# A change to a kernel

A Trainium2 kernel in raw Bass. Each change is traced through the code before it is run; then its result is given, and at the end why.

## The inputs

From the reference program:

~~~python
D_MODEL = 1024
BATCH = 1
SEQ = 256
DEPTH = 2
N_HEADS = 16
HEAD_DIM = D_MODEL // N_HEADS
Q_CHUNK = 64
NEG_INF = -1e30
LN_EPS = 1e-5
MOBA_BLOCK = 256
MOBA_TOPK = 3
NSA_KV_HEADS = 4
NSA_GROUP = N_HEADS // NSA_KV_HEADS
CMP_LEN = 32
CMP_STRIDE = 16
CMP_HIDDEN = 256
SLC_BLOCK = 64
SLC_TOPN = 16
SLC_LOCAL = 2
WINDOW = 512
REL_BUCKETS = 32
REL_MAX_DIST = 128
N_EXPERTS = 32
N_GROUPS = 8
EXPERTS_PER_GROUP = N_EXPERTS // N_GROUPS
TOP_K = 2
D_EXPERT = 512
MOE_BLOCK = 128
N_MOBA_LAYERS = (DEPTH + 1) // 2
N_NSA_LAYERS = DEPTH // 2
DEEPNORM_ALPHA = (2 * DEPTH) ** 0.25
DEEPNORM_BETA = (8 * DEPTH) ** -0.25
kernel_name = 'moba_nsa_deepnorm_grouped_moe'
_drawn_inputs = setup_inputs
def setup_inputs(seed: int = 0) -> dict:
    key = jax.random.key(seed)
    ks = jax.random.split(key, 20)
    nrm = lambda k, shape, s: jax.random.normal(k, shape, jnp.float32) * s
    HD = N_HEADS * HEAD_DIM
    d_in_nsa = HD + 6 * NSA_KV_HEADS * HEAD_DIM + 3 * N_HEADS
    return dict(
        x=nrm(ks[0], (BATCH, SEQ, D_MODEL), 1.0),
        rel_bias=nrm(ks[1], (REL_BUCKETS, N_HEADS), 0.5),
        router_w=nrm(ks[2], (D_MODEL, N_EXPERTS), D_MODEL ** -0.5),
        router_b=nrm(ks[3], (N_EXPERTS,), 0.01),
        ln_g=1.0 + nrm(ks[4], (DEPTH, 2, D_MODEL), 0.05),
        ln_b=nrm(ks[5], (DEPTH, 2, D_MODEL), 0.05),
        moba_w_in=nrm(ks[6], (N_MOBA_LAYERS, D_MODEL, 3 * HD), D_MODEL ** -0.5),
        moba_w_out=nrm(ks[7], (N_MOBA_LAYERS, HD, D_MODEL), DEEPNORM_BETA * HD ** -0.5),
        nsa_w_in=nrm(ks[8], (N_NSA_LAYERS, D_MODEL, d_in_nsa), D_MODEL ** -0.5),
        nsa_w_out=nrm(ks[9], (N_NSA_LAYERS, HD, D_MODEL), DEEPNORM_BETA * HD ** -0.5),
        nsa_pos_k=nrm(ks[10], (N_NSA_LAYERS, CMP_LEN, HEAD_DIM), 0.1),
        nsa_pos_v=nrm(ks[11], (N_NSA_LAYERS, CMP_LEN, HEAD_DIM), 0.1),
        nsa_ck_w1=nrm(ks[12], (N_NSA_LAYERS, CMP_LEN * HEAD_DIM, CMP_HIDDEN), (CMP_LEN * HEAD_DIM) ** -0.5),
        nsa_ck_w2=nrm(ks[13], (N_NSA_LAYERS, CMP_HIDDEN, HEAD_DIM), CMP_HIDDEN ** -0.5),
        nsa_cv_w1=nrm(ks[14], (N_NSA_LAYERS, CMP_LEN * HEAD_DIM, CMP_HIDDEN), (CMP_LEN * HEAD_DIM) ** -0.5),
        nsa_cv_w2=nrm(ks[15], (N_NSA_LAYERS, CMP_HIDDEN, HEAD_DIM), CMP_HIDDEN ** -0.5),
        moe_w_gate=nrm(ks[16], (DEPTH, N_EXPERTS, D_MODEL, D_EXPERT), D_MODEL ** -0.5),
        moe_w_up=nrm(ks[17], (DEPTH, N_EXPERTS, D_MODEL, D_EXPERT), D_MODEL ** -0.5),
        moe_w_down=nrm(ks[18], (DEPTH, N_EXPERTS, D_EXPERT, D_MODEL), DEEPNORM_BETA * D_EXPERT ** -0.5),
    )
def setup_inputs(seed=0):
    import zlib
    import numpy as np
    out = dict(_drawn_inputs(seed))
    spreads = {}
    factors = {'nsa_pos_k': 25.074, 'nsa_pos_v': 2.732}
    for name, (base, spread) in spreads.items():
        noise = np.random.default_rng([zlib.crc32(name.encode()), seed]).standard_normal(out[name].shape)
        drawn = base * np.exp(spread * noise) if base else spread * noise
        out[name] = __import__('jax').numpy.asarray(drawn.astype(out[name].dtype))
    for name, factor in factors.items():
        out[name] = (out[name] * factor).astype(out[name].dtype)
    return out
~~~

## The kernel

This version passes the check below. Parts that the changes do not touch are left out, as marked.

~~~python
from contextlib import ExitStack
import numpy as np
import concourse.bass as bass
from concourse import mybir
F32 = mybir.dt.float32
I32 = mybir.dt.int32
U32 = mybir.dt.uint32
ALU = mybir.AluOpType
ACT = mybir.ActivationFunctionType
AX = mybir.AxisListType.X
P = 128
D = 1024
SEQ = 256
NT = SEQ // P
KT = D // P
HEADS, DH = 16, 64
KV = 4
GROUP = HEADS // KV
# ... lines 19 to 21 left out
N_CMP = (SEQ - CMP_LEN) // CMP_STRIDE + 1
CMP_ROWS = 64
E, EG, NG = 32, 4, 8
# ... lines 25 to 40 left out
def t5_buckets(n):
    exact = BUCKETS // 2
    nf = np.maximum(n, 1).astype(np.float32)
    large = exact + (np.log(nf / np.float32(exact)) / np.float32(np.log(MAX_DIST / exact))
                     * (BUCKETS - exact)).astype(np.int32)
    return np.where(n < exact, n, np.minimum(large, BUCKETS - 1))
def shape_tables():
    p = np.arange(P)
    cols = {}
    cols["ident"] = np.eye(P)
    cols["upto"] = (p[:, None] <= p[None, :]).astype(float)
    cols["ones"] = np.ones((P, P))
    cols["slot2"] = np.tile(np.arange(P), (P, 1))
    e = np.arange(E)
    cols["count_unit"] = np.tile(np.where(e < FIXED, 0, E), (P, 1))
    cols["expert"] = np.tile(e, (P, 1))
    cols["least_cap"] = np.tile(np.where(e < FIXED, CAP_WIDE, CAP_NARROW), (P, 1))
    cols["first8"] = np.tile(NG - np.arange(NG), (P, 1))
    q = np.arange(NT)[None, :, None] * P + p[:, None, None]
    seen = np.arange(16)[None, None, :] * CMP_STRIDE + CMP_LEN - 1 <= q
    cols["seen"] = seen.reshape(P, -1)
    cols["unseen"] = np.where(seen, 0.0, NEG).reshape(P, -1)
    dist = np.arange(BIAS_W) - (P - 1)
    hot = np.zeros((P, BIAS_W))
    hot[t5_buckets(np.maximum(dist, 0)), np.arange(BIAS_W)] = dist >= 0
    hot[BUCKETS] = dist < 0
    cols["bucket"] = hot
    at, place = 0, {}
    for name, c in cols.items():
        place[name] = (at, at + c.shape[1])
        at += c.shape[1]
    return np.ascontiguousarray(np.concatenate(list(cols.values()), 1), dtype=np.float32), place
def after(eng, sem, value):
    if not isinstance(value, int) or value > 0:
        eng.wait_ge(sem, value)
def build(nc, x_in, rel_bias, router_w, router_b, ln_g, ln_b, moba_w_in, moba_w_out, nsa_w_in, nsa_w_out,
# ... lines 77 to 79 left out
    with ctx:
        def sb(name, shape, dt=F32):
            return ctx.enter_context(nc.sbuf_tensor(name, shape, dt))
        def sem(name):
            return ctx.enter_context(nc.semaphore(name))
        def sem2(name):
            return [sem(f"{name}_{l}") for l in range(LAYERS)]
        ring = sb("ring", [P, NSLOT, SLOT])
        xs = sb("xs", [P, NT, D])
        acc = sb("acc", [P, NT, D])
        norm_w = sb("norm_w", [P, 2, D])
        bias = sb("bias", [P, HEADS, SEQ])
        xT = sb("xT", [P, KT, SEQ])
        work = sb("work", [P, 4 * 2048])
        tab = sb("tab", [P, place["bucket"][0]])
# ... lines 95 to 100 stand in the diff
        logit_bias = sb("logit_bias", [P, E])
        norm_cols = sb("norm_cols", [P, 2, LAYERS, KT])
        pos_cols = sb("pos_cols", [P, 2, 16])
        nsa_area = sb("nsa_area", [P, SLOT // 2])
        gate_w = nsa_area[:, 0:464]
        cmp_w2 = nsa_area[:, 464:720].rearrange("p (b f d) -> p b f d", b=2, f=2)
        pos_rows = nsa_area[0:16, 720:976].rearrange("p (b n) -> p b n", b=2)
# ... lines 108 to 111 left out
        gates = nsa_area[:, 1824:1920].rearrange("p (t n) -> p t n", t=NT)
        norm_rows = nsa_area[:, 976:1488]
        cmp_max = sb("cmp_max", [P, NT, HEADS])
        cmp_sum = sb("cmp_sum", [P, NT, HEADS])
# ... lines 116 to 134 left out
        bank = [ctx.enter_context(nc.psum_tensor(f"bank{i}", [P, 512], F32)) for i in range(8)]
        dist_dram = nc.dram_tensor("dist_rows", [HEADS, BIAS_W], F32)
        bucket_rows = acc[0:BUCKETS + 1, 0, 0:BIAS_W]
        dist_row = acc[0:HEADS, 1, 0:BIAS_W]
        def table(name, n=P):
            a, b = place[name]
            return tab[0:n, a:b]
        ident = table("ident")
# ... lines 143 to 146 left out
        qT = work[:, 0:2048].rearrange("p (m q) -> p m q", q=SEQ)
        kT = work[:, 2048:4096].rearrange("p (m q) -> p m q", q=SEQ)
        v_tok = work[:, 4096:6144].rearrange("p (k n) -> p k n", k=NT)
        oT = work[:, 6144:8192].rearrange("p (m q) -> p m q", q=SEQ)
# ... lines 151 to 179 left out
        def cols(w, c):
# ... lines 181 to 251 left out
        loaded = [sem(f"loaded{s}") for s in range(NSLOT + 4)]
        x_loaded, first_loaded = [sem(f"x_loaded{tt}") for tt in range(NT)], [sem(f"first_loaded{k}") for k in range(2)]
        ident_loaded, tables_loaded, small_loaded = sem("ident_loaded"), sem("tables_loaded"), sem("small_loaded")
        norm_loaded = sem("norm_loaded")
        nsa_loaded = sem("nsa_loaded")
        rows_loaded, row_psum, row_copied = sem("rows_loaded"), sem("row_psum"), sem("row_copied")
        order_ready, ordered_ready, xsP_ready = sem("order_ready"), sem2("ordered_ready"), sem("xsP_ready")
        bias_reloaded = sem("bias_reloaded")
        rel_loaded = sem("rel_loaded")
        dist_ready, dist_copied, dist_stored, bias_loaded = (
            sem("dist_ready"), sem("dist_copied"), sem("dist_stored"), sem("bias_loaded"))
        xT_ready, xT_copied = sem("xT_ready"), sem("xT_copied")
        FIRST_BANKS, FIRST_PARTS = (4, 2), ((0, 3), (3, KT))
        proj_ready, proj_dve, proj_act = sem2("proj_ready"), sem2("proj_dve"), sem2("proj_act")
        scores_ready, scores_read = sem2("scores_ready"), sem2("scores_read")
        max_ready, exp_ready, scale_ready, probs_dve, probs_pool = (
            sem2("max_ready"), sem2("exp_ready"), sem2("scale_ready"), sem2("probs_dve"), sem2("probs_pool"))
        probsT_ready, probsT_dve, probsT_act = sem2("probsT_ready"), sem2("probsT_dve"), sem2("probsT_act")
        pv_done, o_copied = sem2("pv_done"), sem2("o_copied")
        mix_ready, mix_added = sem("mix_ready"), sem("mix_added")
# ... lines 272 to 278 stand in the diff
        chidT_psum, chidT_ready = sem("chidT_psum"), sem("chidT_ready")
        ckv_psum, ckv_ready = sem("ckv_psum"), sem("ckv_ready")
        cs_ready, cs_centred, cs_exp, cp_ready = sem("cs_ready"), sem("cs_centred"), sem("cs_exp"), sem("cp_ready")
        csT_psum, csT_dve, csT_act = sem("csT_psum"), sem("csT_dve"), sem("csT_act")
        cpT_psum, cpT_dve, cpT_act = sem("cpT_psum"), sem("cpT_dve"), sem("cpT_act")
        logits_ready, logits_shifted, logits_exp = sem("logits_ready"), sem("logits_shifted"), sem("logits_exp")
        router_sums, router_psum, router_ready = sem("router_sums"), sem("router_psum"), sem("router_ready")
        chosen_ready, ranks_ready, flag_ready = sem("chosen_ready"), sem("ranks_ready"), sem("flag_ready")
# ... lines 287 to 295 left out
        spread_ready, acc_added, acc_started = sem2("spread_ready"), sem2("acc_added"), sem("acc_started")
        dve_chain = sem("dve_chain")
# ... lines 298 to 300 left out
        stored = sem("stored")
# ... lines 302 to 373 left out
        def _(sp):
# ... lines 375 to 423 left out
            def load_spare(l, j, half):
                kind, e = PAIR_USES[j]
                s = slot_no(ring_use["pair", l, 1, j])
                at = slice(half * KT // 2, (half + 1) * KT // 2)
                sp.dma_start(spare_parts[s][half].rearrange("p (t n) -> p t n", t=KT // 2),
                             weights_of(l, kind, 2 + e)[:, at, :]).then_inc(loaded[s], 16)
# ... lines 430 to 485 left out
        def _(pool):
# ... lines 487 to 500 left out
            def load_nsa():
                pool.wait_ge(down_done[0], downs_through(PAIRS - 1))
                nc.gpsimd.memset(gate_w[:, KT * 3 * HEADS:], 0.0).then_inc(pads_ready, 1)
                pool.dma_start(gate_w[:, 0:KT * 3 * HEADS].rearrange("p (t n) -> p t n", t=KT),
# ... lines 505 to 519 left out
            def scale_probs(l):
                for s in range(len(job_pairs[l])):
                    pool.wait_ge(scale_ready[l], s + 1)
                    pr = probs[:, 2 * (s % 3) + 1, 0:P]
                    nc.gpsimd.tensor_scalar(pr, pr, job_scale[:, s % 3, 1, 0:1], None, ALU.mult).then_inc(probs_pool[l], 1)
            def order_columns(l):
                pool.wait_ge(order_ready, 4 * (l + 1))
                for at in range(FIXED, E):
                    n = sorted_at(at // 2) + at % 2
                    e = pool.value_load(order[0:1, n:n + 1], min_val=0, max_val=E - 1)
                    nc.gpsimd.tensor_copy(ordered[:, :, :, at:at + 1],
# ... lines 531 to 544 left out
        def _(pe):
            mm, tr = nc.tensor.matmul, nc.tensor.transpose
# ... lines 547 to 549 left out
            def transpose_x(n, tt, of=xs):
                after(pe, xT_copied, 2 * (NT * n + tt))
                for half in range(2):
                    for t in range(4):
                        last = tr(bank[4 + half][:, t * P:(t + 1) * P], of[:, tt, 4 * half + t::KT], ident)
                    last.then_inc(xT_ready, 1)
            def xT_here(n, tt):
                pe.wait_ge(xT_copied, 2 * (NT * n + tt + 1))
            def normed(l, n, tt):
                k = norm_tiles(l, n, tt)
# ... lines 560 to 567 stand in the diff
                                  start=(t == 0), stop=(t == KT - 1))
                return last
            def project_tok(l, g, w, tt, width=512):
                proj_bank_free(l, g)
                for t in range(KT):
                    last = mm(bank[g % 2][:, 0:width], xT[:, t, tt * P:(tt + 1) * P], w[:, t, 0:width],
                              start=(t == 0), stop=(t == KT - 1))
                return last
            def tile_cols(m):
                return lambda w, t: w[:, t, m * P:(m + 1) * P]
            def attention(l, job, project, compressed=None, transpose_cmp=None):
                n_steps = len(job_pairs[l])
                for s in range(n_steps + 3):
                    if s < n_steps:
# ... lines 582 to 586 left out
                        for a in range(2):
                            mm(bank[2 + a][:, 0:P], both[a]["q"][:, 0:P], both[a]["k"][:, 0:P], start=True, stop=True)
                        for a in range(2):
                            last = mm(bank[2 + a][:, P:3 * P], both[a]["q"][:, P:SEQ], both[a]["k"], start=True, stop=True)
# ... lines 591 to 600 left out
                    if 0 <= s - 2 < n_steps:
# ... lines 602 to 609 left out
                        for a in range(2):
                            for b in range(3):
                                last = tr(bank[4 + a][:, b * P:(b + 1) * P], probs[:, 2 * (j % 3) + a, b * P:(b + 1) * P], ident)
                        last.then_inc(probsT_ready[l], 1)
                    if 0 <= s - 3:
# ... lines 615 to 622 left out
                        elif j == first_window_job:
                            pe.wait_ge(proj_dve[l], 6)
                        ps = [bank[6 + m % 2][DH * a:DH * a + DH, :] for a in range(2)]
                        pt = [probsT[:, 2 * (j % 2) + a, :] for a in range(2)]
                        for a in range(2):
                            mm(ps[a][:, 0:SEQ], both[a]["v"](0), pt[a][:, 0:SEQ], start=br == 0, stop=False)
# ... lines 629 to 639 left out
            def out_piece(l, m):
                if m % 4 == 0:
                    arrived(l, out_uses[l] + m // 4)
                if m == 0:
                    pe.wait_ge(proj_dve[l], 6)
# ... lines 645 to 664 left out
            def sum_router(l, b):
                pe.wait_ge(router_sums, l + 1)
                mm(bank[b][:, 0:2 * E], table("ones"), router_red, start=True, stop=True).then_inc(router_psum, 1)
            def spread_row(l, r):
                if r == 0:
                    pe.wait_ge(rows_loaded, 32 * (l + 1))
                at = slice(32 * r, 32 * r + 1)
                mm(bank[2][:, :], table("ones")[at, :], norm_rows[at, :], start=True, stop=True).then_inc(row_psum, 1)
# ... lines 673 to 676 left out
            def route_tokens(l):
# ... lines 678 to 696 left out
                mm(bank[7][:, E:2 * E], table("ones"), chosen[:, 0, :], start=False, stop=True).then_inc(ranks_ready, 1)
                mm(bank[4][:, 0:E], table("ones"), chosen[:, 0, :], start=True, stop=False)
                mm(bank[4][:, 0:E], table("ones"), chosen[:, 1, :], start=False, stop=True).then_inc(ranks_ready, 1)
# ... lines 700 to 738 left out
            def gate_up(l, i):
                at, cap = slots_of(i)
# ... lines 741 to 762 left out
            def transpose_hidden(l, i):
# ... lines 764 to 768 left out
                else:
                    for m in range(FT):
                        for half in range(2):
                            at = slice(64 * half, 64 * half + 64)
# ... lines 773 to 819 left out
            def spread(l, i):
# ... lines 821 to 825 left out
                for k, b in enumerate(SPREAD_BANKS if i < PAIRS - 1 else LAST_BANKS):
                    tt, n = divmod(k, 2)
                    if i in WIDE_PAIRS:
                        mm(bank[b][:, :], picksT(i)[:, tt, :], y_slot[:, n * 512:(n + 1) * 512], start=True, stop=True).then_inc(spread_ready[l], 1)
# ... lines 830 to 879 left out
            def overflow(l):
                with pe.If(flag[l] > 0):
                    pe.wait_ge(acc_added[l], 4 * PAIRS)
                    tr(bank[6][:, 0:P], ident, ident).then_inc(ov_pe[l], 1)
                    with pe.Fori(0, E) as e:
                        pe.wait_ge(ov_loaded[l], 48 * e + 48)
                        for r in range(2):
# ... lines 887 to 925 left out
                            tr(bank[6][:, 0:P], ident, ident).then_inc(ov_pe[l], 1)
# ... lines 927 to 929 left out
            for tt in range(NT):
                pe.wait_ge(x_loaded[tt], 16)
                for half in range(2):
                    for t in range(4):
                        last = tr(bank[FIRST_BANKS[tt] + half][:, t * P:(t + 1) * P], xs[:, tt, 4 * half + t::KT], ident)
                    last.then_inc(xT_ready, 1)
            xT_here(0, NT - 1)
            def moba_group(g):
# ... lines 938 to 940 left out
                if u % 3 < 2:
                    last = project_T(0, g, slot8(u), [tile_cols(2 * part), tile_cols(2 * part + 1)])
# ... lines 943 to 945 left out
            def first_groups():
                w = slot8(0)
                def part(m, t):
                    return mm(bank[m // 2][:, (m % 2) * SEQ:(m % 2 + 1) * SEQ], tile_cols(m)(w, t), xT[:, t, :],
# ... lines 950 to 964 left out
            mm(bank[6][0:HEADS, 0:BIAS_W], rel_w[:, :], bucket_rows, start=True, stop=True).then_inc(dist_ready, 1)
# ... lines 966 to 968 left out
            def moba_job(h, br):
                if h == 0:
                    pe.wait_ge(proj_dve[0], 3)
                    pe.wait_ge(proj_act[0], 3)
                if h == 8:
                    pe.wait_ge(proj_dve[0], 6)
# ... lines 975 to 980 left out
            experts(0)
            overflow(0)
            def nsa_slot(view, n):
                return view(ring_use["fixed", 1, n, 0])
            def nsa_group(g, half=False):
                if g == 2:
# ... lines 987 to 996 stand in the diff
                part = k % 2
                use = {0: 0, 1: 1, 2: 2, 3: 5, 4: 6}[k // 2]
# ... lines 999 to 1006 stand in the diff
                    if half or g == 8:
                        proj_bank_free(1, g)
                    for tt in ((0,) if half else (1,) if g == 10 else range(NT)):
                        for t in range(KT):
                            last = mm(bank[g % 2][:, tt * 256:(tt + 1) * 256], xT[:, t, tt * P:(tt + 1) * P], w[:, t, 256:512],
                                      start=(t == 0), stop=(t == KT - 1))
                    if half:
                        return
                last.then_inc(proj_ready[1], 1)
            def first_tiles(tt, g):
                w = nsa_slot(slot8, 0)
                for n in range(2):
                    for t in range(KT):
                        last = mm(bank[g][:, n * SEQ + tt * P:n * SEQ + (tt + 1) * P], tile_cols(2 * g + n)(w, t),
                                  xT[:, t, tt * P:(tt + 1) * P], start=(t == 0), stop=(t == KT - 1))
# ... lines 1022 to 1027 left out
            normed(0, 1, 1)
            transpose_x(2, 1)
            first_tiles(0, 1)
            xT_here(2, 1)
            for g in range(2):
                first_tiles(1, g).then_inc(proj_ready[1], 1)
            nsa_group(2)
# ... lines 1035 to 1042 stand in the diff
            pe.wait_ge(pads_ready, 4)
            for lp in range(16):
                for b in range(2):
                    last = mm(bank[2][CMP_ROWS * b:CMP_ROWS * (b + 1), 0:CMP_HID], cmp_in[:, b, lp, :], nsa_slot(slot16, 3 + b)[:, lp, :],
                              start=(lp == 0), stop=(lp == 15))
            last.then_inc(chid_psum, 1)
            nsa_group(5)
            pe.wait_ge(chid_ready, 1)
            for f in range(2):
                last = tr(bank[3][:, f * P:(f + 1) * P], cmp_hid[:, f * P:(f + 1) * P], ident)
            last.then_inc(chidT_psum, 1)
            nsa_group(6)
            pe.wait_ge(chidT_ready, 1)
            for f in range(2):
                for hp in (0, DH):
                    mm(bank[4][hp:hp + DH, 0:P], cmp_w2[:, 0, f, :], cmp_hidT[:, f, :], start=(f == 0), stop=(f == 1))
            for hkv in range(KV):
                at = CMP_ROWS + hkv * N_CMP
                for f in range(2):
                    for g in range(GROUP):
                        last = mm(bank[5][32 * g:32 * g + N_CMP, hkv * DH:(hkv + 1) * DH],
                                  cmp_hidT[:, f, at:at + N_CMP], cmp_w2[:, 1, f, :], start=(f == 0), stop=(f == 1))
            last.then_inc(ckv_psum, 1)
            nsa_group(7)
            pe.wait_ge(ckv_ready, 1 + GROUP)
            pe.wait_ge(proj_dve[1], 4)
            pe.wait_ge(proj_act[1], 3)
            for hkv in range(KV):
                for g in range(GROUP):
                    half = slice(DH * (g % 2), DH * (g % 2) + DH)
                    last = mm(bank[2 + hkv // 2][32 * g:32 * g + 32, hkv % 2 * SEQ:(hkv % 2 + 1) * SEQ],
# ... lines 1074 to 1076 left out
            nsa_group(8)
            pe.wait_ge(csT_dve, 1)
            pe.wait_ge(csT_act, 1)
            for tt in range(NT):
                for hkv in range(KV):
                    at = hkv % 2 * SEQ + tt * P
                    last = tr(bank[6 + tt][:, hkv * P:(hkv + 1) * P], cmp_sT[:, hkv // 2, at:at + P], ident)
            last.then_inc(cs_ready, 1)
            def transpose_cmp():
                pe.wait_ge(cp_ready, 1)
                for b in range(2):
                    for tt in range(NT):
                        for g in (2 * b, 2 * b + 1):
                            last = tr(bank[4 + b][:, (g % 2) * SEQ + tt * P:(g % 2) * SEQ + (tt + 1) * P],
                                      cmp_p[:, tt, 4 * g:4 * g + 4, :].rearrange("p h n -> p (h n)"), ident)
                    last.then_inc(cpT_psum, 1)
            pe.wait_ge(proj_dve[1], 5)
# ... lines 1094 to 1099 left out
            def compressed(h, ps):
                hkv, g = divmod(h, GROUP)
                at = slice(32 * g, 32 * g + N_CMP)
                return mm(ps, cmp_val[at, hkv, :], cmp_pT[at, hkv, :], start=False, stop=True)
            attention(1, nsa_job, nsa_group, compressed, transpose_cmp)
# ... lines 1105 to 1109 left out
        def _(dve):
            v = nc.vector
            links = [0]
            def link(ins):
                links[0] += 1
                ins.then_inc(dve_chain, 1)
                dve.wait_ge(dve_chain, links[0])
            def softmax_steps(l, scale):
# ... lines 1118 to 1130 left out
                for s in range(n_steps + 4):
                    if s < n_steps:
# ... lines 1133 to 1135 left out
                        for a in range(2):
                            for tt, (x, y) in enumerate(((0, P), (P, 3 * P))):
                                last = v.tensor_tensor_reduce(
                                    out=probs[:, 2 * (s % 3) + a, x:y], in0=bank[2 + a][:, x:y], in1=bias_for(2 * m + a, tt),
                                    scale=1.0, scalar=-3e38, op0=ALU.add, op1=ALU.max, accum_out=job_max[:, s % 3, a, tt:tt + 1])
# ... lines 1141 to 1145 left out
                    if s >= 4 and ends_heads(l, s - 4):
                        m = job_pairs[l][s - 4][0]
                        dve.wait_ge(pv_done[l], s - 3)
                        v.tensor_copy(oT[:, m, :], bank[6 + m % 2][:, 0:SEQ]).then_inc(o_copied[l], 1)
# ... lines 1150 to 1164 left out
            def add_piece(l, tt, n):
                dve.wait_ge(mix_ready, 4 * l + (1 if tt == 0 else 3 + n))
                part = slice(n * 512, (n + 1) * 512)
                v.scalar_tensor_tensor(acc[:, tt, part], xs[:, tt, part], ALPHA, bank[2 * tt + n][:, :], ALU.mult, ALU.add).then_inc(mix_added, 1)
            def count_half(tt, n):
                return v.bn_stats(stats[:, tt, 6 * n:6 * n + 6], acc[:, tt, n * 512:(n + 1) * 512])
            def variance(tt):
                link(v.bn_aggr(moments[:, tt, :], stats[:, tt, :]))
                v.tensor_scalar(rstd[:, tt:tt + 1], moments[:, tt, 1:2], EPS, None, ALU.add).then_inc(var_ready, 1)
            def fold_router(l):
# ... lines 1175 to 1182 left out
                v.tensor_reduce(router_red[:, 0:E], over_t(router_t), AX, ALU.add).then_inc(router_sums, 1)
            def centre_router(l, b):
                dve.wait_ge(router_psum, l + 1)
                v.tensor_tensor(logit_bias[:, :], router_bias[:, :], bank[b][:, E:2 * E], ALU.add)
                v.scalar_tensor_tensor(router_t, bank[b][:, 0:E].unsqueeze(1).to_broadcast([P, KT, E]), -1.0 / D, router_t,
                                       ALU.mult, ALU.add).then_inc(router_ready, 1)
            def norm_tile(l, n, tt):
# ... lines 1190 to 1194 left out
                v.scalar_tensor_tensor(xs[:, tt, :], xs[:, tt, :], rstd[:, tt:tt + 1], norm_w[:, 1, :], ALU.mult, ALU.add).then_inc(normed_tiles, 1)
# ... lines 1196 to 1278 left out
            def experts(l):
# ... lines 1280 to 1284 left out
                def add(i):
                    after(dve, acc_added[l], 4 * i)
                    for k, b in enumerate((4, 0, 1, 7)):
# ... lines 1288 to 1290 left out
                        v.tensor_tensor(c, c, bank[b][:, :], ALU.add).then_inc(acc_added[l], 1)
# ... lines 1292 to 1299 left out
                def weigh(i):
                    at, cap = slots_of(i)
# ... lines 1302 to 1356 left out
            def overflow(l):
                with dve.If(flag[l] > 0):
# ... lines 1359 to 1363 left out
                    with dve.Fori(0, E) as e:
                        for r in range(2):
# ... lines 1366 to 1369 left out
                            v.scalar_tensor_tensor(route[:, 6, :, :], slot_of, -float(P * r + 1), expert_cap[:, :].unsqueeze(1).to_broadcast([P, NT, E]),
                                                   ALU.add, ALU.subtract).then_inc(ov_dve[l], 1)
# ... lines 1372 to 1400 left out
            def expert_norm(l):
                for tt in range(NT):
# ... lines 1403 to 1408 left out
                    else:
                        dve.wait_ge(act_stats, ACT_STATS * (l + 1))
                        v.scalar_tensor_tensor(rstd[:, 1:2], squares[:, 0:1], EPS, squares[:, 1:2], ALU.add, ALU.add).then_inc(var_ready, 1)
                    k = norm_tiles(l, 1, tt)
                    dve.wait_ge(row_copied, len(ROW_PAIRS) * (l + 1))
                    for n in range(2):
                        part = slice(n * 512, (n + 1) * 512)
                        v.scalar_tensor_tensor(acc[:, tt, part], bank[LAST_BANKS[2 * tt + n]][:, :],
                                               neg_mean[:, 2:3] if tt else moments[:, tt, 0:1],
                                               norm_w[:, 0, part], ALU.add if tt else ALU.subtract, ALU.mult)
                    dve.wait_ge(std_ready, k)
                    link(v.reciprocal(rstd[:, tt:tt + 1], rstd[:, tt:tt + 1]))
                    for part in last_parts(l, tt):
                        v.scalar_tensor_tensor(xs[:, tt, part], acc[:, tt, part], rstd[:, tt:tt + 1], norm_w[:, 1, part],
                                               ALU.mult, ALU.add).then_inc(normed_tiles, 1)
            for tt in range(NT):
                dve.wait_ge(xT_ready, 2 * tt + 2)
                v.tensor_copy(xT[:, 4:8, tt * P:(tt + 1) * P],
                              bank[FIRST_BANKS[tt] + 1][:, :].rearrange("p (t q) -> p t q", q=P)).then_inc(xT_copied, 1)
            def moba_copy(g):
# ... lines 1429 to 1437 left out
                ins.then_inc(proj_dve[0], 1)
            moba_copy(0)
            dve.wait_ge(dist_ready, 1)
            v.tensor_copy(dist_row, bank[6][0:HEADS, 0:BIAS_W]).then_inc(dist_copied, 1)
# ... lines 1442 to 1452 left out
            def nsa_copy(g):
                dve.wait_ge(proj_ready[1], g + 1)
                if g == 0:
                    ins = copy_cmp_in(v.tensor_copy, 0, bank[0])
                elif g < 7:
                    c = g // 2 - 2
                    ins = v.tensor_scalar(qT[:, 4 * c + 2:4 * c + 4, :].rearrange("p m q -> p (m q)"), bank[0][:, :], DH ** -0.5, None, ALU.mult)
                else:
# ... lines 1461 to 1477 stand in the diff
            v.tensor_copy(cmp_keyT[:, :], bank[4][:, 0:80]).then_inc(ckv_ready, 1)
            for g in range(GROUP):
                at = slice(32 * g, 32 * g + N_CMP)
                v.tensor_copy(cmp_val[at, :, :].rearrange("p h d -> p (h d)"), bank[5][at, 0:KV * DH]).then_inc(ckv_ready, 1)
            v.memset(cmp_p, 0.0).then_inc(cs_centred, 1)
            dve.wait_ge(csT_psum, 1)
# ... lines 1484 to 1488 left out
            for tt in range(NT):
                unseen = table("unseen")[:, 16 * tt:16 * tt + N_CMP].unsqueeze(1).to_broadcast([P, HEADS, N_CMP])
                link(v.tensor_tensor(cp[:, tt, :, :], bank[6 + tt][:, :].rearrange("p (h n) -> p h n", n=32)[:, :, 0:N_CMP], unseen, ALU.add))
            link(v.tensor_reduce(cmp_max[:, :, :], cp, AX, ALU.max))
            v.tensor_tensor(cp, cp, cmp_max[:, :, :].unsqueeze(3).to_broadcast([P, NT, HEADS, N_CMP]), ALU.subtract).then_inc(cs_centred, 1)
            dve.wait_ge(cs_exp, 1)
            link(v.tensor_reduce(cmp_sum[:, :, :], cp, AX, ALU.add))
            link(v.reciprocal(cmp_sum[:, :, :], cmp_sum[:, :, :]))
            gate3 = gates[:, :, :].rearrange("p t (h b) -> p t h b", b=3)
            link(v.tensor_tensor(cmp_sum[:, :, :], cmp_sum[:, :, :], gate3[:, :, :, 0], ALU.mult))
            for tt in range(NT):
                seen_tt = table("seen")[:, 16 * tt:16 * tt + N_CMP].unsqueeze(1).to_broadcast([P, HEADS, N_CMP])
                link(v.tensor_tensor(cp[:, tt, :, :], cp[:, tt, :, :], seen_tt, ALU.mult))
            v.tensor_tensor(cp, cp, cmp_sum[:, :, :].unsqueeze(3).to_broadcast([P, NT, HEADS, N_CMP]), ALU.mult).then_inc(cp_ready, 1)
# ... lines 1503 to 1510 left out
        def _(act):
            s_ = nc.scalar
            act.dma_start(tab[:, 0:P], tables[:, 0:P]).then_inc(ident_loaded, 16)
            def xT_copy(n, tt):
                for half in range(2):
                    act.wait_ge(xT_ready, 2 * (NT * n + tt) + half + 1)
                    s_.copy(xT[:, 4 * half:4 * half + 4, tt * P:(tt + 1) * P],
                            bank[4 + half][:, :].rearrange("p (t q) -> p t q", q=P)).then_inc(xT_copied, 1)
            def softmax_steps(l):
                n_steps = len(job_pairs[l])
                for s in range(n_steps + 2):
                    if ("cmp", 0) in beside[l].get(s, []):
                        act.wait_ge(cpT_psum, 2)
                        s_.copy(cmp_pT[:, 2:4, :].rearrange("p g q -> p (g q)"), bank[5][:, :]).then_inc(cpT_act, 1)
                    if s < n_steps:
                        act.wait_ge(max_ready[l], s + 1)
                        for a in range(2):
                            for tt, (x, y) in enumerate(((0, P), (P, 3 * P))):
                                pr = probs[:, 2 * (s % 3) + a, x:y]
                                last = s_.activation(pr, pr, ACT.Exp, bias=job_max[:, s % 3, a, tt:tt + 1],
# ... lines 1531 to 1535 left out
                    if s >= 2:
# ... lines 1537 to 1539 left out
                        s_.copy(probsT[:, 2 * (j % 2) + 1, :], bank[5][:, 0:3 * P]).then_inc(probsT_act[l], 1)
# ... lines 1541 to 1546 left out
            def squares_of_tile(l):
                act.wait_ge(act_stats, ACT_STATS * l + 2)
                s_.activation(neg_mean[:, 2:3], neg_mean[:, 0:1], ACT.Identity, bias=neg_mean[:, 1:2]).then_inc(act_stats, 1)
                act.wait_ge(act_stats, ACT_STATS * l + 3)
                s_.mul(neg_mean[:, 3:4], neg_mean[:, 2:3], D ** -0.5).then_inc(act_stats, 1)
# ... lines 1552 to 1555 left out
            def norm(l, n):
                for tt in range(NT):
# ... lines 1558 to 1564 left out
                    s_.activation(rstd[:, tt:tt + 1], rstd[:, tt:tt + 1], ACT.Sqrt).then_inc(std_ready, 1)
                    if n == 0 and tt == 0:
                        xT_copy(2 * l + 1, tt)
                        act.wait_ge(normed_tiles, norm_tiles(l, n, tt))
                        s_.copy(xsP[:, tt, :, :], xs[:, tt, :].rearrange("p (d t) -> p t d", t=KT)).then_inc(xsP_ready, 1)
# ... lines 1570 to 1572 left out
            def route_tokens(l):
                act.wait_ge(logits_shifted, l + 1)
                s_.activation(route[:, 0, :, :], route[:, 0, :, :], ACT.Exp).then_inc(logits_exp, 1)
                tt = NT - 1
                act.wait_ge(normed_tiles, norm_tiles(l, 0, tt))
                s_.copy(xsP[:, tt, :, :], xs[:, tt, :].rearrange("p (d t) -> p t d", t=KT)).then_inc(xsP_ready, 1)
                act.wait_ge(xsP_ready, NT * (l + 1))
                s_.mul(total[:, :, :].rearrange("p t d -> p (t d)"), xs[:, :, :].rearrange("p t d -> p (t d)"), ALPHA).then_inc(acc_started, 1)
            def experts(l):
                def gated(i):
# ... lines 1583 to 1585 left out
                    s_.activation(silu[:, 0:n], bank[2][:, 0:n], ACT.Silu).then_inc(silu_ready[l], 1)
                def copy_hidT(i):
                    n = FF if i in WIDE_PAIRS else FF // 2
                    act.wait_ge(hidT_psum[l], i + 1)
                    s_.copy(hidT.rearrange("p m s -> p (m s)")[:, 0:n], bank[4][:, 0:n]).then_inc(hidT_ready[l], 1)
# ... lines 1591 to 1595 left out
                def copy_pickwT(i):
# ... lines 1597 to 1599 left out
                    s_.copy(picksT(i).rearrange("p t q -> p (t q)"), bank[3][:, 0:SEQ]).then_inc(pickwT_ready[l], 1)
                def copy_y(i):
                    act.wait_ge(down_done[l], downs_through(i))
                    after(act, spread_ready[l], 4 * i)
                    if i in WIDE_PAIRS:
                        s_.copy(y_slot[:, 512:1024], bank[6][:, :]).then_inc(y_act[l], 1)
                    else:
                        s_.copy(y_slot[:, 0:512], bank[5][:, :]).then_inc(y_act[l], 1)
                copy_xg(0, 0)
                copy_xg(0, 1)
                for i in range(PAIRS):
# ... lines 1611 to 1632 left out
                    if i in ROW_PAIRS:
                        r = ROW_PAIRS.index(i)
                        act.wait_ge(row_psum, len(ROW_PAIRS) * l + r + 1)
                        s_.copy(norm_w[:, r // 2, r % 2 * 512:(r % 2 + 1) * 512], bank[2][:, :]).then_inc(row_copied, 1)
# ... lines 1637 to 1640 left out
            def overflow(l):
                with act.If(flag[l] > 0):
                    with act.Fori(0, E) as e:
                        for r in range(2):
                            k = e * 12 + 6 * r + 1
                            act.wait_ge(ov_pe[l], k + 1)
                            s_.copy(pick_wT.rearrange("p t q -> p (t q)"), bank[2][:, 0:SEQ]).then_inc(ov_act[l], 1)
                            act.wait_ge(ov_pe[l], k + 2)
                            s_.activation(silu, bank[2][:, :], ACT.Silu).then_inc(ov_silu[l], 1)
                            act.wait_ge(ov_pe[l], k + 4)
                            s_.copy(y_slot[:, 0:512], bank[6][:, :])
                            s_.copy(y_slot[:, 512:1024], bank[7][:, :]).then_inc(ov_act[l], 1)
# ... lines 1653 to 1655 left out
            for tt in range(NT):
                act.wait_ge(xT_ready, 2 * tt + 1)
                s_.copy(xT[:, 0:4, tt * P:(tt + 1) * P],
# ... lines 1659 to 1661 left out
            def moba_copy(g):
# ... lines 1663 to 1665 left out
                if u % 3 == 0:
                    ins = s_.mul(qT[:, 4 * hh + 2:4 * hh + 4, :].rearrange("p m q -> p (m q)"), bank[1][:, :], DH ** -0.5)
                elif u % 3 == 1:
                    ins = s_.copy(kT[:, 4 * hh + 2:4 * hh + 4, :].rearrange("p m q -> p (m q)"), bank[1][:, :])
                else:
                    ins = s_.copy(v_tok[:, 1, hh * 512:(hh + 1) * 512], bank[1][:, :])
                ins.then_inc(proj_act[0], 1)
            for g in (1, 3, 5):
                moba_copy(g)
            softmax_steps(0)
            norm(0, 0)
            route_tokens(0)
            experts(0)
            overflow(0)
            norm(0, 1)
# ... lines 1681 to 1688 stand in the diff
                    c = (g - 3) // 2
                    last = s_.mul(qT[:, 4 * c:4 * c + 2, :].rearrange("p m q -> p (m q)"), bank[1][:, :], DH ** -0.5)
                else:
                    for dst in (0, DH):
                        for a in range(2):
                            last = s_.copy(nsa_kT[dst:dst + DH, (g - 7) // 2, 2 * a:2 * a + 2, :].rearrange("p j q -> p (j q)"),
# ... lines 1695 to 1700 stand in the diff
            act.wait_ge(chidT_psum, 1)
            s_.copy(cmp_hidT[:, :, :].rearrange("p f n -> p (f n)"), bank[3][:, 0:CMP_HID]).then_inc(chidT_ready, 1)
            nsa_copy(7)
            act.wait_ge(csT_psum, 1)
            s_.copy(cmp_sT[:, 1, :], bank[3][:, :]).then_inc(csT_act, 1)
            act.wait_ge(cs_centred, 2)
            cp = cmp_p[:, :, :, 0:N_CMP].rearrange("p t h n -> p (t h) n")
            s_.activation(cp, cp, ACT.Exp).then_inc(cs_exp, 1)
# ... lines 1709 to 1716 left out
def kernel(**inputs):
# ... lines 1718 to 1721 left out
    for name in _INS:
        a = np.ascontiguousarray(inputs[name])
# ... lines 1724 to 1728 left out
    out = nc.dram_tensor("out", (1, SEQ, D), F32, kind="ExternalOutput").ap()
    build(nc, *args, place, out)
    return run_bass_kernel_spmd(nc, [arrays], core_ids=[0]).results[0]["out"]
~~~

## The check

Each version is built for the chip and then run in the instruction-level simulator with its race detector on. The run must end, and the outputs must be finite and agree with the reference within bounds. A version can fail by a data race, a semaphore race, a deadlock, NaN or inf, wrong values, a read of memory that it has not written, or a refusal by the build. The simulator fills memory that was never written with NaN and refuses most reads of bytes that still belong to an earlier tile. The race detector takes semaphore waits and drains, with what follows from them, as order. Queue order serves between TensorE's matmuls and transposes, except in the row-tile case below; on another engine it does not order a compute instruction's write after an earlier compute instruction's read, whatever the distance. It also counts as data races, when nothing orders them, two engines on one PSUM bank and 32-partition quadrant, reads included; two matmuls from different row tiles of one tiling mode into one bank and quadrant; and two Pool instructions in which different Q7 cores both read or both write the same 16 partitions, the cores being counted from each operand's start partition. A wait on an engine's compute instruction covers its earlier compute instructions. Most reads of SBUF or PSUM bytes last written under another tensor's name are refused, padding included.

## Change 1, to the kernel above

~~~diff
--- before.py
+++ after.py
@@ -95,6 +95,7 @@
         softmax_area = sb("softmax_area", [P, SLOT])
         probs = softmax_area[:, 0:18 * P].rearrange("p (j k) -> p j k", k=3 * P)
         probsT = softmax_area[:, 18 * P:30 * P].rearrange("p (j k) -> p j k", k=3 * P)
+        gate_halves = probs[:, 0, 0:SEQ]
         rel_w = sb("rel_w", [BUCKETS + 1, HEADS])
         router = sb("router", [P, (KT - 1) * E + P])
         router_bias = sb("router_bias", [P, E])
@@ -272,7 +273,7 @@
         var_ready, std_ready, normed_tiles = sem("var_ready"), sem("std_ready"), sem("normed_tiles")
         act_stats = sem("act_stats")
         pads_ready = sem("pads_ready")
-        gate_ready, gate_exp, gates_ready = sem("gate_ready"), sem("gate_exp"), sem("gates_ready")
+        gate_copied, gate_exp, gate_tokens = sem("gate_copied"), sem("gate_exp"), sem("gate_tokens")
         cpos_ready = sem("cpos_ready")
         cin_ready = sem("cin_ready")
         chid_psum, chid_ready = sem("chid_psum"), sem("chid_ready")
@@ -560,8 +561,9 @@
                 pe.wait_ge(normed_tiles, k)
             def proj_bank_free(l, g):
                 after(pe, proj_dve[l] if g % 2 == 0 else proj_act[l], g // 2)
-            def project_T(l, g, w, lhs_cols):
-                proj_bank_free(l, g)
+            def project_T(l, g, w, lhs_cols, free=False):
+                if not free:
+                    proj_bank_free(l, g)
                 for n, pick_cols in enumerate(lhs_cols):
                     for t in range(KT):
                         last = mm(bank[g % 2][:, n * SEQ:(n + 1) * SEQ], pick_cols(w, t), xT[:, t, :],
@@ -987,10 +989,10 @@
                     proj_bank_free(1, g)
                     pe.wait_ge(nsa_loaded, NSA_LOADS)
                     pe.wait_ge(pads_ready, 3)
-                    for tt in range(NT):
-                        for t in range(KT):
-                            last = mm(bank[0][:, tt * P:(tt + 1) * P], xT[:, t, tt * P:(tt + 1) * P],
-                                      gate_w[:, t * 3 * HEADS:t * 3 * HEADS + P], start=(t == 0), stop=(t == KT - 1))
+                    for t in range(KT):
+                        at = 64 * (t % 2)
+                        last = mm(bank[0][at:at + 3 * HEADS, 0:SEQ], gate_w[:, t * 3 * HEADS:(t + 1) * 3 * HEADS], xT[:, t, :],
+                                  start=(t < 2), stop=(t >= KT - 2))
                     last.then_inc(proj_ready[1], 1)
                     return
                 k = g if g < 2 else g - 1
@@ -999,8 +1001,10 @@
                 if part == 0:
                     arrived(1, use)
                 w = nsa_slot(slot8, use)
+                if g == 4:
+                    pe.wait_ge(gate_copied, 2)
                 if g < 7:
-                    last = project_T(1, g, w, [tile_cols(2 * part), tile_cols(2 * part + 1)])
+                    last = project_T(1, g, w, [tile_cols(2 * part), tile_cols(2 * part + 1)], free=(g == 4))
                 elif part == 0:
                     last = project_T(1, g, w, [tile_cols(0), tile_cols(1)])
                 else:
@@ -1035,8 +1039,14 @@
             for b in range(2):
                 last = tr(bank[6][:, b * 16:(b + 1) * 16], pos_rows[:, b, :], ident[0:16, 0:16])
             last.then_inc(cpos_ready, 1)
-            for g in (3, 4):
-                nsa_group(g)
+            nsa_group(3)
+            pe.wait_ge(gate_copied, 2)
+            for tt in range(NT):
+                for at in (0, 64):
+                    last = mm(bank[6][:, 64 + 3 * HEADS * tt:64 + 3 * HEADS * (tt + 1)], gate_halves[at:at + 3 * HEADS, tt * P:(tt + 1) * P],
+                              ident[at:at + 3 * HEADS, at:at + 3 * HEADS], start=(at == 0), stop=(at == 64))
+            last.then_inc(gate_tokens, 1)
+            nsa_group(4)
             for b in range(2):
                 arrived(1, 3 + b)
             pe.wait_ge(cin_ready, 1)
@@ -1461,17 +1471,17 @@
                     ins = v.tensor_copy(nsa_v[:, (g - 8) // 2, :, :].rearrange("p k n -> p (k n)"), bank[0][:, :])
                 ins.then_inc(proj_dve[1], 1)
             nsa_copy(0)
-            dve.wait_ge(gate_exp, 1)
-            link(v.tensor_scalar(gates[:, :, :], gates[:, :, :], 1.0, None, ALU.add))
-            v.reciprocal(gates[:, :, :], gates[:, :, :]).then_inc(proj_dve[1], 1)
             dve.wait_ge(cpos_ready, 1)
             link(v.tensor_copy(pos_cols[:, :, :].rearrange("p b l -> p (b l)"), bank[6][:, 0:32]))
-            dve.wait_ge(proj_dve[1], 2)
+            dve.wait_ge(proj_dve[1], 1)
             dve.wait_ge(proj_act[1], 1)
             cin = cmp_in[:, :, :, 0:KV * N_CMP]
             for b in range(2):
                 last = v.tensor_tensor(cin[:, b, :, :], cin[:, b, :, :], pos_cols[:, b, :].unsqueeze(2).to_broadcast([P, 16, KV * N_CMP]), ALU.add)
             last.then_inc(cin_ready, 1)
+            dve.wait_ge(gate_exp, 1)
+            link(v.tensor_scalar(gates[:, :, :], gates[:, :, :], 1.0, None, ALU.add))
+            v.reciprocal(gates[:, :, :], gates[:, :, :]).then_inc(proj_dve[1], 1)
             nsa_copy(4)
             nsa_copy(6)
             dve.wait_ge(ckv_psum, 1)
@@ -1681,8 +1691,8 @@
             act.wait_ge(proj_ready[1], 2)
             copy_cmp_in(s_.copy, 1, bank[1]).then_inc(proj_act[1], 1)
             act.wait_ge(proj_ready[1], 3)
-            s_.activation(gates[:, :, :], bank[0][:, 0:NT * P].rearrange("p (t n) -> p t n", n=P)[:, :, 0:3 * HEADS],
-                          ACT.Exp, scale=-1.0).then_inc(gate_exp, 1)
+            for at in (0, 64):
+                s_.copy(gate_halves[at:at + 3 * HEADS, :], bank[0][at:at + 3 * HEADS, 0:SEQ]).then_inc(gate_copied, 1)
             def nsa_copy(g):
                 act.wait_ge(proj_ready[1], g + 1)
                 if g < 7:
@@ -1695,6 +1705,9 @@
                                            bank[1][DH * a:DH * a + DH, :])
                 last.then_inc(proj_act[1], 1)
             nsa_copy(3)
+            act.wait_ge(gate_tokens, 1)
+            s_.activation(gates[:, :, :], bank[6][:, 64:64 + NT * 3 * HEADS].rearrange("p (t n) -> p t n", n=3 * HEADS),
+                          ACT.Exp, scale=-1.0).then_inc(gate_exp, 1)
             act.wait_ge(chid_psum, 1)
             s_.activation(cmp_hid[:, :], bank[2][:, 0:CMP_HID], ACT.Gelu_apprx_tanh).then_inc(chid_ready, 1)
             nsa_copy(5)
~~~

### Trace

1. Hunks in order.
   - `gate_halves = probs[:, 0, 0:SEQ]` is a new view of `softmax_area`, columns 0..255.
   - The semaphores `gate_ready` and `gates_ready` go; `gate_copied` and `gate_tokens` come; `gate_exp` stays.
   - `project_T` gains `free`, which skips `proj_bank_free`.
   - PE group 2 now writes `bank[0][at:at+48, 0:256]` for at 0 and 64, with the gate weights stationary.
   - Group 4 waits `gate_copied >= 2` in place of the bank wait.
   - After group 3, PE runs four matmuls into `bank[6][:, 64:160]`, then increments `gate_tokens`.
   - DVE moves the two gate instructions behind the `cin_ready` block, and its wait on `proj_dve[1]` drops from 2 to 1.
   - ACT copies two halves of bank 0 into `gate_halves`, and later reads bank 6 for the Exp.

2. Group 2 accumulation. For t=0, at=0 and `start` is true; for t=1, at=64 and `start` is true. For t=2..5 neither flag is set. For t=6 (at=0) and t=7 (at=64) `stop` is true. Does the second `start` wipe the first group? The outputs are partitions 0..47 (quadrants 0 and 1) and 64..111 (quadrants 2 and 3). By the Trainium skill's PSUM page, a first matmul clears bits only over the bank and the quadrants written, so the two groups stay apart. The even t sum lies in one half and the odd t sum in the other. The contraction is 128 rows for all eight, so there is one row tile. Shapes: stationary [128, 48], moving [128, 256], output [48, 256]. The arithmetic holds.

3. ACT copies. `act.wait_ge(proj_ready[1], 3)` covers both halves, since matmuls complete in program order. ACT reads 48 partitions from 0 and 48 from 64 and writes the same partitions of `gate_halves`; two increments bring `gate_copied` to 2. Only the written partitions are read afterwards: `gate_halves[at:at + 3 * HEADS, ...]`. Whether another live view covers these `softmax_area` columns at that moment depends on lines left out, so it stays open.

4. Counts on `proj_dve[1]`. `nsa_copy(0)` gives 1, the reciprocal gives 2, `nsa_copy(4)` gives 3 and `nsa_copy(6)` gives 4. DVE's `wait_ge(proj_dve[1], 1)` needs only its own copy. Group 6 asks for 3 and still means that group 4's bank 0 was emptied. Group 4 would have asked for 2, which is now met only after `gate_tokens`; the replacement `pe.wait_ge(gate_copied, 2)` covers ACT's reads of bank 0, its last readers. That part closes.

5. Could the new order deadlock? PE: group 2, position transposes, group 3 (needs `proj_act[1] >= 1`, given by ACT after `proj_ready[1] >= 2`), `gate_copied >= 2` (ACT after group 2), token matmuls, group 4, then `cin_ready`. DVE reaches `cin_ready` from `cpos_ready`, its own copy and `proj_act[1] >= 1`, without `gate_exp`. ACT runs `nsa_copy(3)`, then `gate_tokens`. `gate_exp` follows, and DVE goes on. No cycle.

6. The token matmuls, by hand. tt=0, at=0: stationary `gate_halves[0:48, 0:128]`, moving `ident[0:48, 0:48]`, output `bank[6][:, 64:112]`, start. tt=0, at=64: stationary `gate_halves[64:112, 0:128]`, moving `ident[64:112, 64:112]`, the same output, accumulating. tt=1 repeats this on columns 112:160. Values: each output is the half's transpose, and the two add to the full gate logit; columns 64..159 match ACT's read `64:64 + NT * 3 * HEADS`.

7. Do the two at values fall in one row tile? The operands start at partition 0 and at partition 64 with 48 contraction rows, so each takes a 64-row tile, at rows 0 and 64. The TensorE page of the skill says that the row of the tile comes from where the operands start in SBUF. Both write all 128 partitions of bank 6. The PSUM page says that different row tiles may not access one bank at the same time, that software must synchronise them, and that violating this raises an error or gives wrong sums. Between the at=0 and at=64 matmuls stands no wait at all: the loop issues one right after the other. Queue order does not serve across row tiles. So two matmuls of one tiling mode, from different row tiles, meet in one bank and all its quadrants, on the same bytes too. This is a data race on every schedule.

8. Neighbours in bank 6. PE earlier wrote `bank[6][:, 0:32]`, and DVE reads it with `v.tensor_copy(pos_cols..., bank[6][:, 0:32])` after `cpos_ready`. Is that read finished before the first token matmul writes bank 6? The waits of PE in between are `proj_act[1] >= 1`, `arrived(1, 1)` for the weights, and `gate_copied >= 2`. The first and last come from ACT, which in its printed lines waits only on `proj_ready[1]`. `arrived` is left out, but a weight arrival is not DVE's position copy. `cin_ready`, which would imply the copy, is waited on only after group 4. Thus a PE write and a DVE read of one bank and its quadrants are unordered, although the columns are disjoint. A second bank conflict.

9. ACT's Exp on bank 6 follows `gate_tokens`, and nothing orders it after DVE's position read either, so the two readers may meet in the bank: a third instance of step 8's gap. The later transposes into `bank[6 + tt]` come after `csT_dve`, which DVE gives after `gate_exp`, so that reuse closes. The first layer 1 softmax write into `probs` is by DVE, also after `gate_exp`, hence after PE's read of `gate_halves`.

10. Weighing. Counts, shapes and sums hold and no cycle appears. The unsynchronised pair of row tiles at 0 and 64 accumulating into one region of bank 6 is certain; the unordered DVE read of bank 6 against those matmuls adds a second fault of the same kind. Both would be reported as data races before any output is compared. The forecast is a data race, a PSUM bank conflict on bank 6.

Verdict before the run: it fails with a data race (chance of passing: 3 in 100).

### Result

The version failed with a data race.

~~~text
PsumBankConflict: PSUM bank conflict (core 0): PE WRITE(bank6) and the earlier DVE READ(bank6) both use PSUM bank 6, partitions 0-31, and nothing orders them: the earlier instruction is DVE instruction #357 and engine PE is only synchronized with DVE instructions through #356.
Prior Instruction I-8739 : DVE TensorCopy wait:S[cpos_ready]>=1 out=[dt.float32@pos_cols_set:[[32, 128], [1, 32]]] in=[dt.float32@bank6_set:[[512, 128], [1, 32]]]  update:S[dve_chain]++1
Current Instruction I-5101 :  PE Matmult wait:S[gate_copied]>=2 out=[dt.float32@bank6_set+64:[[512, 128], [1, 48]]] in=[dt.float32@tab_set:[[680, 48], [1, 48]], dt.float32@softmax_area_set:[[4096, 48], [1, 128]]] start_tensor_calc=True stop_tensor_calc=False tile_size=(64, 128) tile_position=(0, 0) 
~~~

## Trying a fix

Step 8 found this fault: PE's write of columns 64..111 in `bank[6]` and DVE instruction #357, the read of columns 0..31, are unordered. PE needs a wait on `cin_ready`, which follows that read. Step 7's row tiles 0 and 64 also need one 128-row tile.

~~~diff
--- before.py
+++ after.py
@@ -992,5 +992,5 @@
                     for t in range(KT):
                         at = 64 * (t % 2)
-                        last = mm(bank[0][at:at + 3 * HEADS, 0:SEQ], gate_w[:, t * 3 * HEADS:(t + 1) * 3 * HEADS], xT[:, t, :],
+                        last = mm(bank[0][at:at + 64, 0:SEQ], gate_w[:, t * 3 * HEADS:t * 3 * HEADS + 64], xT[:, t, :],
                                   start=(t < 2), stop=(t >= KT - 2))
                     last.then_inc(proj_ready[1], 1)
@@ -1042,8 +1042,9 @@
             nsa_group(3)
             pe.wait_ge(gate_copied, 2)
+            pe.wait_ge(cin_ready, 1)
             for tt in range(NT):
                 for at in (0, 64):
-                    last = mm(bank[6][:, 64 + 3 * HEADS * tt:64 + 3 * HEADS * (tt + 1)], gate_halves[at:at + 3 * HEADS, tt * P:(tt + 1) * P],
-                              ident[at:at + 3 * HEADS, at:at + 3 * HEADS], start=(at == 0), stop=(at == 64))
+                    last = mm(bank[6][:, 64 + 3 * HEADS * tt:64 + 3 * HEADS * (tt + 1)], gate_halves[:, tt * P:(tt + 1) * P],
+                              ident[:, at:at + 3 * HEADS], start=(at == 0), stop=(at == 64))
             last.then_inc(gate_tokens, 1)
             nsa_group(4)
@@ -1693,5 +1694,5 @@
             act.wait_ge(proj_ready[1], 3)
             for at in (0, 64):
-                s_.copy(gate_halves[at:at + 3 * HEADS, :], bank[0][at:at + 3 * HEADS, 0:SEQ]).then_inc(gate_copied, 1)
+                s_.copy(gate_halves[at:at + 64, :], bank[0][at:at + 64, 0:SEQ]).then_inc(gate_copied, 1)
             def nsa_copy(g):
                 act.wait_ge(proj_ready[1], g + 1)
~~~

The `cin_ready` wait orders DVE's read before PE's write, and through `gate_tokens` before ACT's. DVE reaches `cin_ready` without `gate_exp`, so no cycle forms. Groups of 64 weight columns fill all 128 rows of `gate_halves`; the last reaches column 400, inside the zeroed padding. Columns of `ident` select 48 rows per half, so the extra rows meet zeros. An unprinted user of `softmax_area` remains the chief risk; a pass is likely. Chance of passing: 86 in 100.

The patched version passed the check.

The pass confirms the three hunks together. The wait cures the bank conflict; the 128-row operands remove the row-tile pair, though no run tested either change alone. The wait asks for slightly more than the copy: DVE's two additions into `cmp_in` now also precede the token matmuls and group 4, which gives up that overlap. The old `cin_ready` wait after group 4 is now redundant. The patched version was not run on a chip.

## Why change 1 failed

The deciding rule is in the message and the Trainium skill's PSUM page: two engines on one bank and quadrant need an order, although the columns are disjoint.

In the passing kernel the same copy was safe because, after the position transposes that it reads, no printed PE write to bank 6 came before PE's wait on `cin_ready`, which follows the copy.

A chip is exposed too: the page gives `PSUM_COLLISION` and wrong reads where the accesses overlap. Whether these two overlap in time is not run. For writes from different row tiles of one tiling mode into one bank and quadrant, as in the row-tile pair, the page gives the same error or wrong sums.

The trace in hindsight. The forecast was right. Step 8 decided it: it names the DVE copy, the PE write and the waits that fail to join them. Step 10 is false in one sentence, "Both would be reported as data races": the message reports only the DVE read, which the step lists second, at the first token matmul (`tile_position=(0, 0)`), before the matmul at 64 is reached. Step 7's row-tile conflict stands by the skill page but is not run, since the checker stopped earlier and the patched version no longer has the pair. Step 9's closing by `csT_dve` rests on left-out lines. Step 3's doubt about other views of `softmax_area` is not settled by the failure; the patched version, still using that view and now all 128 of its rows, showed no fault.

To carry over. When a change puts a new matmul output into free columns of a PSUM bank, list every engine's reads and writes in the same bank and 32-partition quadrants, and find the wait that orders each pair from two engines; also check that matmuls from different row tiles of one tiling mode do not write one bank and quadrant without a wait or a drain between them.
